# A change to a kernel

A Trainium2 kernel in raw Bass. Each change is traced through the code before it is run; then its result is given, and at the end why.

## The inputs

From the reference program:

~~~python
D_MODEL = 1024
BATCH = 1
SEQ = 512
DEPTH = 1
CHUNK = 64
N_META = 16
D_MIX = D_MODEL
HEAD_DIM = 64
LRU_WIDTH = D_MIX // 4
LRU_HEADS = LRU_WIDTH // HEAD_DIM
CONV_A = 4
LRU_C = 8.0
FOX_WIDTH = D_MIX // 2
FOX_HEADS = FOX_WIDTH // HEAD_DIM
Q_BLOCK = 128
RWKV_WIDTH = D_MIX - LRU_WIDTH - FOX_WIDTH
RWKV_HEADS = RWKV_WIDTH // HEAD_DIM
W_RANK = 64
A_RANK = 64
G_RANK = 128
V_RANK = 32
GN_EPS = 64e-5
A_COLS = 2 * LRU_WIDTH
B_COLS = 3 * FOX_WIDTH + FOX_HEADS
C_COLS = 3 * RWKV_WIDTH + W_RANK + A_RANK + G_RANK
D_IN = A_COLS + B_COLS + C_COLS
C_SPLITS = (RWKV_WIDTH, 2 * RWKV_WIDTH, 3 * RWKV_WIDTH, 3 * RWKV_WIDTH + W_RANK, 3 * RWKV_WIDTH + W_RANK + A_RANK)
D_FF = 2816
CONV_F = 3
EPS = 1e-6
DEPTH_2 = 2
GRID_W = 64
CTX_LEN = 256
A_Q_HEADS = 8
A_KV_HEADS = 2
A_GROUP = A_Q_HEADS // A_KV_HEADS
A_WINDOW = 128
A_BLOCK = 128
B_HEADS = 4
NA_ROWS = 8
NA_COLS = 16
C_CHANNELS = 256
C_CONV_WIDTH = 31
A_Q_W = A_Q_HEADS * HEAD_DIM
A_KV_W = A_KV_HEADS * HEAD_DIM
def setup_inputs(seed=0):
    out = dict(first_inputs(seed))
    for name, value in second_inputs(seed + 1).items():
        if name != "x":
            out[name + "_2"] = value
    return out
def setup_inputs(seed=0):
    import zlib
    import numpy as np
    out = dict(_drawn_inputs(seed))
    spreads = {}
    factors = {'lru_gate_a_b': 29.652,
     'lru_gate_x_b': 8.0,
     'rwkv_w_up': 8.0,
     'rwkv_ln_b': 5.088,
     'ctx_2': 7.267,
     'c_ctx_2': 2.995,
     'b_mod_2': 8.0,
     'a_sink_2': 42.024,
     'nat_bias_2': 64.0,
     'conv_b_2': 8.0,
     'conv_ln_g_2': 22.104,
     'conv_ln_b_2': 53.144}
    for name, (base, spread) in spreads.items():
        noise = np.random.default_rng([zlib.crc32(name.encode()), seed]).standard_normal(out[name].shape)
        drawn = base * np.exp(spread * noise) if base else spread * noise
        out[name] = jnp.asarray(drawn.astype(out[name].dtype))
    for name, factor in factors.items():
        out[name] = (out[name] * factor).astype(out[name].dtype)
    return out
~~~

## The kernel

This version passes the check below. Parts that the changes do not touch are left out, as marked.

~~~python
import collections
from contextlib import ExitStack
import numpy as np
import concourse.bass as bass
from concourse import mybir
F32 = mybir.dt.float32
ALU = mybir.AluOpType
ACT = mybir.ActivationFunctionType
AX = mybir.AxisListType
P = 128
D = 1024
KD = D // P
# ... lines 13 to 24 left out
D_FF = 2816
FT = D_FF // P
# ... lines 27 to 100 left out
    both = ("ident", "ones", "fold")
# ... lines 102 to 112 left out
CONSTS = constants()
# ... lines 114 to 130 left out
N_IN, N_OUT, N_UP, N_DOWN = 12, 4, FT, FT // 2
# ... lines 132 to 138 left out
        self.sem, self.base = sem, 0
    def of(self, n):
        return self.base + n
# ... lines 142 to 145 left out
        self.eng, self.sem, self.n = eng, sem, 0
# ... lines 147 to 157 left out
class Stream:
    def __init__(self, ring, loaded, chunks, slots):
# ... lines 160 to 163 left out
        self.issued = self.taken = 0
# ... lines 165 to 167 left out
        self.before, self.turn = [], []
# ... lines 169 to 173 left out
    def take(self):
        self.taken += 1
        return self.taken - 1
# ... lines 177 to 188 left out
    def issue(self, sp):
        for dst, src in self.ahead:
            sp.dma_start(dst, src).then_inc(self.loads, 16)
        self.ahead = []
        while self.issued < self.limit:
            n, before = self.issued, self.before[self.issued]
            if self.slots[n] not in self.home:
                break
            if before is not None:
                if before not in self.freed_by:
                    break
                sp.wait_ge(*self.freed_by[before])
            elif self.slots[n] in self.clear:
                sp.wait_ge(*self.clear[self.slots[n]])
            sp.dma_start(self.slot(n), self.chunks[n]).then_inc(self.landed(n)[0], 16)
# ... lines 204 to 209 stand in the diff
        n = min(width - at, BANK - (off + at) % BANK)
        out.append((at, n))
        at += n
    return out
def products(k, groups, evacuate, beside=None):
    nc = k.nc
    ready, free_v, free_s = k.sig["product"], k.sig["taken_v"], k.sig["taken_s"]
    places = groups[0]["places"]
    def turn(i):
        return i // 2 + 1
    with nc.Block() as block:
        @block.tensor
        def _(pe):
            for i, g in enumerate(groups):
                for n in g.get("needs", ()):
# ... lines 225 to 316 left out
def attention(k, pairs, prob, before=None):
# ... lines 318 to 323 left out
    with ExitStack() as ctx:
# ... lines 325 to 329 left out
        S = [k.psf[:, 2 * BANK * h:2 * BANK * (h + 1)] for h in range(2)]
# ... lines 331 to 335 left out
        with nc.Block() as block:
            @block.tensor
            def _(pe):
# ... lines 339 to 355 left out
                    for h in range(2):
                        pe.wait_ge(probs.sem, probs.of(2 * i + h + 1))
                        for t, (col, _) in enumerate(u["tiles"]):
                            mm = pe.transpose(T[0:u["turn"], h * nt + t, 0:n], prob[i % NB][0:n, h, col:col + u["turn"]],
                                              k.c("ident")[0:n, 0:n])
                    mm.then_inc(turned.sem, 1)
                def mix(i):
                    u = pairs[i]
                    n, nt = u["n"], len(u["tiles"])
                    if i >= 1:
                        pe.wait_ge(out_taken.sem, out_taken.of(i))
                    pe.wait_ge(pt_ready.sem, pt_ready.of(i + 1))
                    for t, (_, kn) in enumerate(u["tiles"]):
                        for h in range(2):
                            mm = pe.matmul(O[HD * h:HD * h + HD, 0:n], u["values"][h][t], probT[0:kn, i % 2, h * nt + t, 0:n],
# ... lines 371 to 377 stand in the diff
                    turn(i)
                    if i >= 1:
                        mix(i - 1)
                mix(N - 1)
            @block.vector
            def _(dve):
                steps = k.steps(dve, "v")
                def row_min(i):
                    u = pairs[i]
                    n, b = u["n"], prob[i % NB]
                    if u.get("before"):
                        u["before"](dve, steps)
                    if i >= NB:
                        dve.wait_ge(turned.sem, turned.of(i - NB + 1))
                    if u["sink"] is not None:
# ... lines 393 to 468 left out
def first_norm(k, xt, hT, dram, tables):
    nc, c1 = k.nc, k.c1
    ps = k.ps
# ... lines 472 to 474 left out
    const, const1, cols1 = tables
# ... lines 476 to 565 left out
def first_block(k):
    nc = k.nc
    stream, c1 = k.stream, k.c1
    with ExitStack() as outer:
        hT = k.hT
        with ExitStack() as ctx:
# ... lines 572 to 577 left out
            first_norm(k, xt, hT, k.dram, k.tables)
# ... lines 579 to 613 left out
def mixer_inputs(k, sb, hT, OT, G, bonusT, kap, bet, kti, rho, bend, kend, vv, Wend, forget):
    nc, c1, c, stream = k.nc, k.c1, k.c, k.stream
    ps = k.ps
    sg_ = k.sig
    ready, taken = sg_["product"], sg_["taken_s"]
    shifted, activated, summed, read_s, read_v = (sg_[n] for n in ("tokens_shifted", "low", "made", "moved", "taken_v"))
# ... lines 620 to 653 left out
        bank = 4 + 2 * (j % 2)
        return ps[:, bank:bank + 2, 0:HALF1]
    with nc.Block() as block:
        @block.tensor
        def _(pe):
            def project(i):
# ... lines 660 to 662 left out
                if i >= 2:
                    pe.wait_ge(taken.sem, taken.of(i - 1))
# ... lines 665 to 671 left out
                elif kind == "v":
# ... lines 673 to 689 left out
            def product(j, lhsT, rhs):
                if 2 <= j < 10:
                    pe.wait_ge(read_s.sem, read_s.of(j - 1))
                elif 10 <= j < 12:
                    pe.wait_ge(read_v.sem, read_v.of(j - 9))
                elif j >= 12:
# ... lines 696 to 701 left out
            for i in range(len(jobs)):
# ... lines 703 to 707 left out
                elif i == 3:
                    for g in range(2):
                        product(2 + g, up[HD:P, g * P:(g + 1) * P], at_)
                elif i == 4:
# ... lines 712 to 714 left out
                elif i == 6:
# ... lines 716 to 718 left out
                elif i == 12:
# ... lines 720 to 722 left out
                elif i == 14:
# ... lines 724 to 728 left out
        def _(act):
            steps = k.steps(act, "s")
            def evacuate(i):
# ... lines 732 to 737 left out
                elif kind == "xa":
                    y = act.activation(halves(xa[:, x, PAD:]), src, ACT.Identity)
                elif kind == "ya":
                    y = act.activation(halves(ya[:, x, :]), src, ACT.Gelu_apprx_tanh)
                elif kind == "forget":
                    y = act.activation(halves(f0), src[0:FOX_HEADS], ACT.Identity, bias=c1("fox_f_bias", 0)[0:FOX_HEADS])
                else:
# ... lines 745 to 754 left out
                    elif kind == "v":
# ... lines 756 to 760 left out
                y.then_inc(taken.sem, 1)
                if i >= FIRST_STORE:
                    act.wait_ge(taken.sem, taken.of(i + 1))
                    store(i - FIRST_STORE)
            def store(m):
# ... lines 766 to 772 left out
                elif kind == "v":
# ... lines 774 to 789 left out
            for i in range(len(jobs)):
# ... lines 791 to 796 left out
                elif i == 2:
                    for g in range(2):
                        read(g, sg[:, g, :], ACT.Sigmoid, bias=c1("rwkv_w0", g))
                elif i == 3:
                    for g in range(2):
                        read(2 + g, a[:, g, :], ACT.Sigmoid, bias=c1("rwkv_a0", g))
                elif i == 4:
# ... lines 804 to 808 left out
                elif i == 5:
# ... lines 810 to 812 left out
                elif i == 6:
# ... lines 814 to 816 left out
                elif i == FORGET:
# ... lines 818 to 821 left out
                elif i == 14:
# ... lines 823 to 826 left out
                elif i == 16:
# ... lines 828 to 831 left out
                elif i == 20:
# ... lines 833 to 835 left out
            act.wait_ge(taken.sem, taken.of(len(jobs)))
        @block.vector
        def _(dve):
            steps = k.steps(dve, "v")
            def shift(i):
                t = ORDER[i]
                x = pc[:, t, 1:T1 + 1]
                dve.wait_ge(taken.sem, taken.of(i + 1))
# ... lines 844 to 898 left out
            dve.wait_ge(taken.sem, taken.of(10))
# ... lines 900 to 909 left out
            dve.wait_ge(taken.sem, taken.of(FORGET + 1))
# ... lines 911 to 947 left out
    for s in (ready, taken):
# ... lines 949 to 960 left out
def delta_tiles(k, sb, OT, kap, bet, kti, rho, bend, kend, vv, Wend, modulation, decay):
    nc, c = k.nc, k.c
    ps = k.ps
# ... lines 964 to 978 left out
    made, moved, lifted, widened = (k.sig[n] for n in ("made", "moved", "lifted", "widened"))
# ... lines 980 to 1101 left out
    S = len(lists[0])
# ... lines 1103 to 1113 left out
    copied, folded = k.sig["copied"], k.sig["folded"]
    with nc.Block() as block:
        @block.tensor
        def _(pe):
            def stage(t, s):
                if s >= 1:
                    pe.wait_ge(moved.sem, moved.of(at(t, s - 1)))
                    pe.wait_ge(lifted.sem, lifted.of(at_act(t, s - 1)))
                elif t >= 1:
                    pe.wait_ge(moved.sem, moved.of(at(t - 1, S - 1)))
# ... lines 1124 to 1127 left out
            def link(i):
# ... lines 1129 to 1131 left out
                if ch == 0:
                    pe.wait_ge(moved.sem, moved.of(at(t, S - 1)))
# ... lines 1134 to 1151 left out
            for n, (t, s, i) in enumerate(slots):
# ... lines 1153 to 1157 left out
                if batch < BATCHES and j < BATCH:
                    chunk = BATCH * batch + j
                    if chunk == 0:
                        pe.wait_ge(copied.sem, copied.of(1))
                    elif j == 0:
# ... lines 1163 to 1165 left out
                elif batch < BATCHES:
                    pe.wait_ge(copied.sem, copied.of(batch + 2))
                    modulation.fold(pe, rows, ps[:, MOD, :]).then_inc(folded.sem, 1)
        @block.vector
        def _(dve):
# ... lines 1171 to 1175 left out
            for n, (t, s, i) in enumerate(slots):
                if t is not None:
# ... lines 1178 to 1180 left out
                    steps.tell(moved.sem)
# ... lines 1182 to 1199 left out
        def _(act):
            steps = k.steps(act, "s")
            def expand(t):
# ... lines 1203 to 1205 left out
                act.wait_ge(moved.sem, moved.of(at(t, 0)))
# ... lines 1207 to 1212 left out
            steps.tell(copied.sem)
            for n, (t, s, i) in enumerate(slots):
# ... lines 1215 to 1220 left out
                if batch < BATCHES and j == BATCH - 1:
# ... lines 1222 to 1224 left out
                    act.copy(rows[:, :], ps[:, MOD, 0:2 * P]).then_inc(copied.sem, 1)
                if t is not None and s == 0:
                    expand(t)
            act.wait_ge(copied.sem, copied.of(BATCHES + 1))
# ... lines 1229 to 1235 left out
    for x in (made, moved):
# ... lines 1237 to 1244 left out
    copied.close(BATCHES + 1)
    for x in (folded, collected):
        x.close(BATCHES)
def group_norm(k, sb, OT, bonusT, G):
    nc, c, c1, ps = k.nc, k.c, k.c1, k.ps
# ... lines 1250 to 1252 left out
    made, moved, rooted, turned_over, spread, loads = (k.sig[n] for n in ("made", "moved", "rooted", "fine", "product", "load"))
    SUMS = 4
    def spread_sums(g):
        return ps[:, 2 * g:2 * g + 2, 0:HALF1]
    with nc.Block() as block:
        @block.tensor
        def _(pe):
            for g in range(2):
                for h in range(2):
                    mm = pe.matmul(ps[:, 2 * g + h, 0:HALF1], c("head_ones"), OT[:, g, h * HALF1:(h + 1) * HALF1], start=True,
                                   stop=True, skip_group_check=True)
                mm.then_inc(made.sem, 1)
            for g in range(2):
                pe.wait_ge(moved.sem, moved.of(g + 1))
                for h in range(2):
                    b = 32 * (2 * g + h)
# ... lines 1269 to 1274 stand in the diff
                    b = slice(32 * (2 * g + h), 32 * (2 * g + h) + 32)
# ... lines 1276 to 1281 stand in the diff
            steps(act.activation(eps[:, 1:2], k.one, ACT.Sqrt))
            act.wait_ge(moved.sem, moved.of(2))
            act.wait_ge(made.sem, made.of(3))
            act.activation(root[:, :], ps[:, SUMS, 0:HALF1], ACT.Sqrt, scale=1.0 / HD, bias=eps[:, 0:1]).then_inc(rooted.sem, 1)
        @block.vector
        def _(dve):
            steps = k.steps(dve, "v")
            steps.free(dve.memset(eps[:, 0:1], GN_EPS))
            for g in range(2):
                x = OT[:, g, :]
                dve.wait_ge(made.sem, made.of(g + 1))
                steps(dve.scalar_tensor_tensor(halves(x), spread_sums(g), -1.0 / HD, halves(x), ALU.mult, ALU.add))
                dve.tensor_tensor(sq[:, g, :], x, x, ALU.mult).then_inc(moved.sem, 1)
            dve.wait_ge(rooted.sem, rooted.of(1))
            dve.reciprocal(root[:, :], root[:, :]).then_inc(turned_over.sem, 1)
            for g in range(2):
# ... lines 1298 to 1308 left out
    for s in (moved, spread):
# ... lines 1310 to 1343 left out
def mix_out(k, sb, mixT, OT, hT):
    nc, c, c1, ps, psf, stream = k.nc, k.c, k.c1, k.ps, k.psf, k.stream
# ... lines 1346 to 1357 left out
    made, copied, taken, rooted, summed = (k.sig[n] for n in ("made", "low", "taken_v", "rooted", "added"))
    rescaled, normed, turned, moved_v, moved_s = (k.sig[n] for n in ("fine", "normed", "turned", "moved", "taken_s"))
# ... lines 1360 to 1365 left out
    def bank_of(e):
# ... lines 1367 to 1369 left out
    with nc.Block() as block:
        @block.tensor
        def _(pe):
            def project(e):
                at, n, j = tiles[e]
                if e >= 3:
                    pe.wait_ge(taken.sem, taken.of(e - 1))
                for half in range(2):
                    for c_ in range(KD):
                        mm = pe.matmul(ps[0:n, bank_of(e) + half, :], lhs(c_, at, n), weights(half, c_), start=c_ == 0,
                                       stop=c_ == KD - 1, skip_group_check=True)
                mm.then_inc(made.sem, 1)
            def turn(e):
                n = tiles[e][1]
                pe.wait_ge(normed.sem, normed.of(e + 1))
                if e == 1:
                    pe.wait_ge(taken.sem, taken.of(1))
# ... lines 1387 to 1397 left out
                    q = 32 * (c_ % 4)
                    mm = pe.matmul(ps[q:q + 32, 6 + half, :], lhs(c_, 0, 32), weights(half, c_), start=c_ < 4, stop=c_ >= 4,
                                   skip_group_check=True)
            mm.then_inc(made.sem, 1)
            pe.wait_ge(copied.sem, copied.of(1))
            for half in range(2):
                mm = pe.matmul(ps[0:SEEN, 4 + half, :], c("fold")[:, N_META - SEEN:N_META], part[:, half, :], start=True, stop=True,
                               skip_group_check=True)
            mm.then_inc(made.sem, 1)
            project(1)
            project(2)
            turn(0)
            turn(1)
            project(3)
            turn(2)
            project(4)
# ... lines 1414 to 1419 stand in the diff
            steps = k.steps(act, "s")
            def root(which, e, src):
                n = tiles[e][1]
                q = ssq[0:n, which, e:e + 1]
                steps(act.activation(junk[0:n, :], src, ACT.Square, accum_out=q))
                act.activation(q, q, ACT.Sqrt, scale=1.0 / D, bias=eps[0:n, :]).then_inc(rooted.sem, 1)
            def norm(e):
                n, j = tiles[e][1], tiles[e][2]
                act.wait_ge(made.sem, made.of(e + 2))
                root(0, e, psf[0:n, bank_of(e) * BANK:(bank_of(e) + 2) * BANK])
                act.wait_ge(summed.sem, summed.of(e + 1))
                root(1, e, y[0:n, j, :])
                act.wait_ge(rescaled.sem, rescaled.of(e + 1))
                if e >= 2:
                    act.wait_ge(turned.sem, turned.of(e - 1))
# ... lines 1435 to 1445 left out
            steps.tell(copied.sem)
# ... lines 1447 to 1457 left out
        def _(dve):
# ... lines 1459 to 1463 left out
            def add(e):
# ... lines 1465 to 1467 left out
                src = psf[0:n, bank_of(e) * BANK:(bank_of(e) + 2) * BANK]
                steps(dve.scalar_tensor_tensor(scaled[0:n, e % 2, :], src, q, row[0:n, :], ALU.mult, ALU.mult))
                dve.sem_inc(taken.sem, 1)
# ... lines 1471 to 1495 left out
    copied.close(1)
    rooted.close(2 * E)
    for s in (taken, summed, rescaled, normed, turned, moved_v, moved_s):
        s.close(E)
def feed_forward(k, hT):
    with ExitStack() as ctx:
        actT = k.alloc(ctx)("actT", [P, FT, SEQ])
# ... lines 1503 to 1506 left out
def feed_down(k, sb, actT):
    nc, c, ps, psf, stream = k.nc, k.c, k.ps, k.psf, k.stream
# ... lines 1509 to 1520 left out
    ready, done, taken, rooted, meant, rooted2 = (k.sig[n] for n in ("product", "made", "taken_v", "rooted", "meant2", "rooted2"))
    shifted, normed, turned, moved_v, moved_s = (k.sig[n] for n in ("shifted", "normed", "turned", "moved", "taken_s"))
# ... lines 1523 to 1529 left out
    bank_of = {4: 0, 0: 2, 5: 0, 1: 4, 2: 2, 3: 0}
    with nc.Block() as block:
        @block.tensor
        def _(pe):
            def add(cc, kk, j):
                s = stream.slot(chunks[cc]).rearrange("p (k c) -> p k c", k=2)
                f = 2 * cc + kk
                for half in range(2):
                    mm = pe.matmul(ps[:, 2 * j + half, :], actT[:, f, P * j:P * j + P], s[:, kk, half * BANK:(half + 1) * BANK],
                                   start=f == 0, stop=f == FT - 1, skip_group_check=True)
# ... lines 1540 to 1547 left out
            def turn(t):
                pe.wait_ge(normed.sem, normed.of(nth[t] + 1))
                for c_ in range(KD):
                    mm = pe.transpose(ps[:, bank_of[t] + c_ // 4, (c_ % 4) * P:(c_ % 4 + 1) * P], u[:, t, c_ * P:(c_ + 1) * P],
                                      c("ident"))
                mm.then_inc(turned.sem, 1)
            def moved(n):
# ... lines 1555 to 1562 left out
                stream.freed(chunks[cc], ready.sem, ready.of(cc + 1))
            end(0)
            end(1)
            pe.wait_ge(taken.sem, taken.of(1))
            turn(4)
            end(2)
            pe.wait_ge(taken.sem, taken.of(2))
            turn(0)
            moved(1)
            turn(5)
            end(3)
            for cc in late:
                stream.freed(chunks[cc], done.sem, done.of(NTL))
            pe.wait_ge(taken.sem, taken.of(3))
            turn(1)
# ... lines 1578 to 1583 stand in the diff
            steps = k.steps(act, "s")
            def root(j):
                act.wait_ge(done.sem, done.of(j + 1))
                q = ssq[:, j:j + 1]
                steps(act.activation(junk[:, :], psf[:, D * j:D * j + D], ACT.Square, accum_out=q))
                act.activation(q, q, ACT.Sqrt, scale=1.0 / D, bias=eps[:, 0:1]).then_inc(rooted.sem, 1)
            def norm(t):
                act.wait_ge(meant.sem, meant.of(nth[t] + 1))
                act.activation(rstd[:, t:t + 1], mv[:, t, 1:2], ACT.Sqrt, bias=eps[:, 1:2]).then_inc(rooted2.sem, 1)
                act.wait_ge(shifted.sem, shifted.of(nth[t] + 1))
                act.activation(u[:, t, :], y[:, t, :], ACT.Identity, scale=rstd[:, t:t + 1],
                               bias=shift[:, t:t + 1]).then_inc(normed.sem, 1)
            def move(t):
                act.wait_ge(turned.sem, turned.of(turns.index(t) + 1))
                w = int(t >= NTL)
                for c_ in range(4, KD):
                    steps.free(act.activation(uT[:, c_, P * t:P * t + P], ps[:, bank_of[t] + 1, (c_ - 4) * P:(c_ - 3) * P],
# ... lines 1601 to 1621 left out
        def _(dve):
# ... lines 1623 to 1633 left out
            def add(j):
# ... lines 1635 to 1638 left out
                dve.sem_inc(taken.sem, 1)
                steps(dve.tensor_tensor(y[:, j, :], scaled[:, j % 2, :], y[:, j, :], ALU.add))
            def move(t):
                dve.wait_ge(turned.sem, turned.of(turns.index(t) + 1))
                w = int(t >= NTL)
                for c_ in range(4):
                    steps.free(dve.tensor_scalar(uT[:, c_, P * t:P * t + P], ps[:, bank_of[t], c_ * P:(c_ + 1) * P],
# ... lines 1646 to 1675 left out
    for s in (done, taken, rooted):
# ... lines 1677 to 1679 left out
def feed_up(k, sb, hT, actT):
# ... lines 1681 to 1686 left out
    ready, copied, conved, gelued, mixed = (k.sig[x] for x in ("product", "taken_s", "fine", "low", "taken_v"))
    with nc.Block() as block:
        @block.tensor
        def _(pe):
            for j in range(FT):
                n = k.stream.take()
                k.stream.wait(pe, n)
                if j >= 2:
                    pe.wait_ge(copied.sem, copied.of(j - 1))
                for gv in range(2):
                    w = column_chunk(k, n, gv)
                    for c_ in range(KD):
                        for h in range(2):
                            mm = pe.matmul(k.ps[:, 4 * (j % 2) + 2 * gv + h, 0:HALF], w(c_),
                                           hT[:, c_, FIRST + h * HALF:FIRST + (h + 1) * HALF], start=c_ == 0, stop=c_ == KD - 1,
# ... lines 1702 to 1707 stand in the diff
            def gelu(j):
                act.wait_ge(conved.sem, conved.of(j + 1))
                g = conv[:, j % 2, 0, :]
                act.activation(g, g, ACT.Gelu_apprx_tanh).then_inc(gelued.sem, 1)
            for j in range(FT):
                act.wait_ge(ready.sem, ready.of(j + 1))
                if j >= 2:
                    act.wait_ge(conved.sem, conved.of(j - 1))
                for gv in range(2):
                    b = 4 * (j % 2) + 2 * gv
                    steps.free(act.copy(halves(raw[:, j % 2, gv, :]), k.ps[:, b:b + 2, 0:HALF]))
                steps.tell(copied.sem)
                if j >= 1:
                    gelu(j - 1)
            gelu(FT - 1)
            act.wait_ge(gelued.sem, gelued.of(FT))
        @block.vector
        def _(dve):
# ... lines 1726 to 1730 left out
            for j in range(FT):
                dve.wait_ge(copied.sem, copied.of(j + 1))
                if j >= 2:
                    dve.wait_ge(mixed.sem, mixed.of(j - 1))
                for tap in range(3):
                    for gv in range(2):
                        x = raw[:, j % 2, gv, tap:tap + SEQ]
                        y = conv[:, j % 2, gv, :]
                        cw = c1("ffn_conv", tap * 2 * FT + gv * FT + j)
# ... lines 1740 to 1747 left out
            mix(FT - 1)
            dve.wait_ge(mixed.sem, mixed.of(FT))
# ... lines 1750 to 1752 left out
    for s in (ready, copied, conved, gelued, mixed):
        s.close(FT)
# ... lines 1755 to 1774 left out
def norm_tiles(k, nt, x, residual=None, summed=None, to_next=None, store=None, keep=None, back=None):
    nc, sg = k.nc, k.sig
    ready, taken, meant, rooted = sg["product"], sg["taken_v"], sg["meant"], sg["rooted"]
    meant2, rooted2, normed, made, moved = sg["meant2"], sg["rooted2"], sg["normed"], sg["made"], sg["moved"]
    stored = sg["stored"]
    products_, grow, gb = residual or (None, None, None)
    total, gb, placed = summed or (x, gb, None)
    PLACES = 2 if to_next else 4
    def sum_of(t):
        return k.psf[:, D * (t % PLACES):D * (t % PLACES) + D] if placed else total[:, t, :]
# ... lines 1785 to 1787 left out
    with ExitStack() as ctx:
# ... lines 1789 to 1800 left out
        with nc.Block() as block:
            @block.tensor
            def _(pe):
                for t in range(nt + 2):
                    for half in range(2):
                        if placed and t < nt:
                            if half == 0 and t >= PLACES:
                                pe.wait_ge(taken.sem, taken.of(t - PLACES + 1))
                            if half == 0 and back:
                                pe.wait_ge(back[t].sem, back[t].of(16))
                            bank = k.ps[:, 2 * (t % PLACES) + half, :]
                            pe.matmul(bank, k.c("ident"), half_of(total[:, t, :], half), start=True, stop=False, skip_group_check=True)
                            placed(pe, t, half, bank).then_inc(ready.sem, 1)
                        elif products_ and t < nt:
                            i = 2 * t + half
                            if i >= 4:
                                pe.wait_ge(taken.sem, taken.of(i - 3))
# ... lines 1818 to 1823 stand in the diff
                            for c_ in range(KD):
                                mm = pe.transpose(k.ps[:, 4 + 2 * (s % 2) + c_ // 4, (c_ % 4) * P:(c_ % 4 + 1) * P],
                                                  u[:, s, c_ * P:(c_ + 1) * P], k.c("ident"))
                            mm.then_inc(made.sem, 1)
            @block.vector
            def _(dve):
                steps = k.steps(dve, "v")
                def combine(t, half):
                    if placed:
                        dve.wait_ge(ready.sem, ready.of(2 * t + half + 1))
                    elif products_:
                        w, i = int(t >= NTL), 2 * t + half
                        dve.wait_ge(ready.sem, ready.of(i + 1))
                        xh = half_of(x[:, t, :], half)
                        steps(dve.tensor_tensor(tmp[:, half, :], k.ps[:, i % 4, :], half_of(grow[:, w, :], half), ALU.mult))
                        dve.sem_inc(taken.sem, 1)
# ... lines 1840 to 1854 left out
                for t in range(nt + 1):
# ... lines 1856 to 1858 left out
                    if s >= 0:
                        if first:
# ... lines 1861 to 1863 left out
                            if placed:
                                dve.sem_inc(taken.sem, 1)
# ... lines 1866 to 1887 left out
            def _(act):
                steps = k.steps(act, "s")
                for t in range(nt + 2):
# ... lines 1891 to 1903 left out
                    if to_next and t >= 2:
# ... lines 1905 to 1910 left out
                        steps.tell(moved.sem)
# ... lines 1912 to 1928 left out
    if placed or products_:
        ready.close(2 * nt)
        taken.close(nt if placed else 2 * nt)
# ... lines 1932 to 1936 left out
    if to_next:
        for s in (meant2, rooted2, shifted, made, moved):
            s.close(nt)
def last_norm(k, nt, x, total, gb, placed):
    nc, sg = k.nc, k.sig
    ready, totalled, meant, rooted, normed, stored, loads = (sg[n] for n in ("product", "squared", "meant", "rooted", "normed", "stored", "load"))
    with ExitStack() as ctx:
# ... lines 1944 to 1948 left out
        with nc.Block() as block:
            @block.tensor
            def _(pe):
                for t in range(nt):
                    for half in range(2):
# ... lines 1954 to 1956 left out
                        mm = placed(pe, t, half, bank)
# ... lines 1958 to 1997 left out
def gate_rows(k, sb, l, mod, nw):
    nc, c = k.nc, k.c
    made, moved, loads = k.sig["made"], k.sig["moved"], k.sig["load"]
# ... lines 2001 to 2004 left out
    with nc.Block() as block:
# ... lines 2006 to 2012 left out
        def _(dve):
            steps = k.steps(dve, "v")
            for i, (w, c_) in enumerate(todo):
# ... lines 2016 to 2018 left out
                dve.tensor_tensor(diag[:, i % 2, :, :], c("ident").unsqueeze(1).to_broadcast([P, 4, P]), gate,
                                  ALU.mult).then_inc(moved.sem, 1)
# ... lines 2021 to 2025 left out
        def _(pe):
            for i in range(len(todo)):
                pe.wait_ge(moved.sem, moved.of(i + 1))
# ... lines 2029 to 2031 left out
    moved.close(len(todo))
    loads.close(32)
    return grow, gb
def layer(k, l, x, mod, a, b):
# ... lines 2036 to 2041 left out
    with ExitStack() as outer:
        z = k.alloc(outer)("z", [P, 2, conv_width(nq)])
        with ExitStack() as inner:
# ... lines 2045 to 2061 left out
            with ExitStack() as scope:
                sbs = k.alloc(scope)
                near = sbs("near", [P, NB // 2, BIAS_ROWS, GRID_W])
                tables = sbs("tables", [P, CONSTS[3][0].shape[1]])
                k.at.update({n: (tables, v) for n, v in CONSTS[3][1].items()})
                raw = [near[:, 0], near[:, 1], far[:, 0], far[:, 1]]
                k.stream.ahead = bias_loads(k, l, raw) + [(tables[:, :], k.dram["const3"])]
# ... lines 2069 to 2085 left out
    with ExitStack() as inner:
# ... lines 2087 to 2089 left out
        with ExitStack() as scope:
            placed = experts(k, k.alloc(scope), l, x, mod, ntq, moe, u, mixT)
            if last:
                last_norm(k, ntq, x, moe, gb, placed)
            else:
                norm_tiles(k, ntq, x, summed=(moe, gb, placed), to_next=(moe, by_channel_tile(b), k.mod[:, l + 1], 0), back=k.back)
# ... lines 2096 to 2101 left out
def project2(k, sb, uT, nq, qa, ka, qb, kb, va, vb, cin, pad, z, zt, raw, bias, tmp):
    nc, c, c2, stream = k.nc, k.c, k.c2, k.stream
    ps, psf = k.ps, k.psf
    ready, taken, loads = k.sig["product"], k.sig["taken_s"], k.sig["load"]
# ... lines 2106 to 2126 left out
    with nc.Block() as block:
        @block.tensor
        def _(pe):
            def project(i):
# ... lines 2131 to 2133 left out
                if i >= 2:
                    pe.wait_ge(taken.sem, taken.of(i - 1))
# ... lines 2136 to 2150 left out
            def rotate(r):
# ... lines 2152 to 2155 left out
                pe.wait_ge(taken.sem, taken.of(4 + r + 1))
# ... lines 2157 to 2169 left out
            def flip(h):
                if h == 0:
                    pe.wait_ge(z_done.sem, z_done.of(1))
                elif h == 1:
# ... lines 2174 to 2181 left out
            for i in range(len(jobs)):
# ... lines 2183 to 2185 left out
                elif i == QB:
                    rotate(1)
                    turn_z()
                elif i == QB + 1:
                    rotate(2)
                elif i == KB:
                    turn_back()
                    rotate(3)
                elif i == KB + 1:
                    rotate(4)
                elif VB <= i < VB + NB:
                    flip(i - VB)
        @block.scalar
        def _(act):
            steps = k.steps(act, "s")
            def evacuate(i):
# ... lines 2202 to 2213 left out
                x.then_inc(taken.sem, 1)
            for i in range(len(jobs)):
# ... lines 2216 to 2219 left out
                elif i == KB:
# ... lines 2221 to 2229 left out
        def _(dve):
# ... lines 2231 to 2238 left out
            dve.wait_ge(taken.sem, taken.of(4))
# ... lines 2240 to 2284 left out
    taken.close(len(jobs))
# ... lines 2286 to 2343 left out
def project_out(k, mixT, z, ntq):
    chunks = [k.stream.take() for _ in range(N_OUT2)]
    ready = k.sig["product"]
    def products_(pe, t, half, bank):
# ... lines 2348 to 2359 left out
    return products_
PAIR_CHUNKS = 24
def experts(k, sb, l, x, mod, ntq, moe, u, uT):
    nc, c, c2 = k.nc, k.c, k.c2
    ps, psf = k.ps, k.psf
    stream = k.stream
    PAIRS = N_EXP // 2
# ... lines 2367 to 2371 left out
    GB, UB, CG, CU, MISC = 0, 2, 4, 5, 6
# ... lines 2373 to 2393 left out
    if G:
# ... lines 2395 to 2397 left out
        table = sb("table", [P, NT2, PAIRS, 3])
# ... lines 2399 to 2415 left out
    with nc.Block() as block:
        @block.tensor
        def _(pe):
            def listing(n, m, at, lhs, lo, tiles, cols, first=0):
                for t in range(tiles):
                    mm = pe.matmul(ps[first:first + m, MISC + 1, at:at + cols], lhs(t), table[:, lo + t, n, 3 - cols:3],
# ... lines 2422 to 2502 left out
                                      gatC[:, i // 2, i % 2, :, :, :].rearrange("p a h s -> p (a h s)"), c("ident"))
                mm.then_inc(gtr.sem, 1)
            def turn_hidden(n, part):
                pe.wait_ge(hid.sem, hid.of(PARTS * n + part + 1))
                for c_ in range(KD if part == 0 else KD // 2):
                    bank = GB + c_ // 4 if part == 0 else CG
                    src = (hidL if part == 0 else hidC)[:, c_ * P:(c_ + 1) * P]
                    mm = pe.transpose(ps[:, bank, (c_ % 4) * P:(c_ % 4 + 1) * P], src, c("ident"))
                mm.then_inc(htr.sem, 1)
            def scatter(n):
                for i in range(N_SC):
                    if n >= 1 or i >= 2:
                        pe.wait_ge(added.sem, added.of(N_SC * n + i - 1))
                    t, half = i // 2, i % 2
                    pe.matmul(ps[:, MISC + half, :], gtL[:, n % 2, t, :], yeL[:, half * BANK:(half + 1) * BANK], start=True, stop=True,
# ... lines 2518 to 2523 stand in the diff
                gather(0)
            for n in range(PAIRS):
                xs = (lambda c_, par: xsL[:, c_, par, :], lambda c_, par: xsC[:, c_, par, :])
                ht = (lambda c_, par: htL[:, c_, par * HD:(par + 1) * HD],
                      lambda c_, par: htC[:, c_ % 4, HD * par + CAP_C * (c_ // 4):HD * par + CAP_C * (c_ // 4) + CAP_C])
                def context_taken():
                    pe.wait_ge(hts.sem, hts.of(PARTS * (n + 1)))
                    if n < LAST:
                        pe.wait_ge(xs_.sem, xs_.of(PARTS * (n + 2)))
                pe.wait_ge(xs_.sem, xs_.of(PARTS * (n + 1)))
                matrix(n, 0, GB, CG, *xs)
                if G and n == 0:
                    list_targets(0)
                pe.wait_ge(yes.sem, yes.of(PARTS * n))
                matrix(n, 1, UB, CU, *xs, before_context=(lambda: list_slots(1)) if G and n == 0 else None)
# ... lines 2539 to 2564 left out
        def _(dve):
            steps = k.steps(dve, "v")
            def is_slot(out, table, n, lo, hi, cap):
                t = table[:, lo:hi, 2 * n:2 * n + 2].unsqueeze(3).to_broadcast([P, hi - lo, 2, cap])
# ... lines 2569 to 2573 left out
            def choose(n):
# ... lines 2575 to 2577 left out
                elif n >= 1:
# ... lines 2579 to 2650 left out
            if G:
                steps.free(dve.tensor_copy(table[:, :, :, 0:2], aff[:, :, :].rearrange("p t (n a) -> p t n a", a=2)))
                steps.free(dve.tensor_copy(table[:, :, :, 2], c("token").unsqueeze(2).to_broadcast([P, NT2, PAIRS])))
# ... lines 2654 to 2686 left out
        def _(act):
# ... lines 2688 to 2697 left out
            for n in range(PAIRS):
                act.wait_ge(used.sem, used.of(PAIR_CHUNKS * n + 8))
                act.activation(hidL[:, :], psf[:, GB * BANK:(GB + 2) * BANK], ACT.Silu).then_inc(silu.sem, 1)
# ... lines 2701 to 2709 left out
                act.copy(htL[:, :, :], psf[:, GB * BANK:(GB + 2) * BANK].rearrange("p (k s) -> p k s", k=KD)).then_inc(hts.sem, 1)
# ... lines 2711 to 2772 left out
    def placed(pe, t, half, bank):
# ... lines 2774 to 2777 left out
    return placed
def route(k, sb, spare, uT, aff, pos, ntq, x, mod, moe, growL, growC):
    nc, c, c2 = k.nc, k.c, k.c2
    made, moved, low = k.sig["made"], k.sig["moved"], k.sig["low"]
    ps = k.ps
# ... lines 2783 to 2798 left out
    with nc.Block() as block:
        @block.tensor
        def _(pe):
# ... lines 2802 to 2807 left out
            pe.wait_ge(halved.sem, halved.of(2))
            for t in range(ntq):
                mm = pe.matmul(ps[:, 3, t * N_EXP:(t + 1) * N_EXP], part[:, t * P:(t + 1) * P], c("fold")[:, 0:N_EXP], start=True,
                               stop=True, skip_group_check=True)
            mm.then_inc(made.sem, 1)
            def gate_row(i):
                pe.wait_ge(row_diag.sem, row_diag.of(i + 1))
                out = row_of(i)[1]
                pe.matmul(out, c("ones")[:, 0:out.shape[0]], diag[:, i % 2, :, :].rearrange("p a q -> p (a q)"), start=True,
                          stop=True, skip_group_check=True).then_inc(row_made.sem, 1)
            for i in range(2):
                gate_row(i)
            pe.wait_ge(moved.sem, moved.of(1))
            for t, rows, at in places:
                mm = pe.matmul(ps[rows, 1, at:at + P], aff[:, t, :], c("ident"), start=True, stop=True, skip_group_check=True)
# ... lines 2823 to 2828 stand in the diff
            mm.then_inc(made.sem, 1)
        @block.scalar
        def _(act):
            steps = k.steps(act, "s")
            def gate_row(i):
                w, h = row_jobs[i]
                if i >= 2:
                    act.wait_ge(row_made.sem, row_made.of(i - 1))
                for q in range(4):
                    g = 5 * KD + 4 * h + q
                    steps.free(act.activation(diag[:, i % 2, q, :], c("ident"), ACT.Identity, scale=mod[:, g, w:w + 1]))
                steps.tell(row_diag.sem)
            gate_row(0)
            act.wait_ge(made.sem, made.of(1))
            act.copy(part[:, 0:half], ps[:, 0, 0:half]).then_inc(halved.sem, 1)
# ... lines 2844 to 2862 left out
        def _(dve):
# ... lines 2864 to 2881 left out
            steps.tell(moved.sem)
# ... lines 2883 to 2896 left out
            dve.sem_inc(moved.sem, 1)
# ... lines 2898 to 2908 left out
    moved.close(2)
# ... lines 2910 to 2912 left out
SIGNALS = ["product", "taken_v", "taken_s", "load", "squared", "rooted", "meant", "meant2", "rooted2", "shifted", "normed", "scores", "row_max", "exp", "probs",
           "turned", "pt", "out", "out_taken", "low", "fine", "fin2", "made", "moved", "flipped", "stored",
           "multiplied", "used", "choice", "xs", "gatd", "gtr", "gts", "silu", "hid", "htr", "hts", "yes", "scat",
           "added", "kept", "row_made", "row_diag", "halved", "listed", "indexed", "fetched", "begun", "gains_in", "tables_in", "eps_set", "summed", "targeted", "weighed", "latents_done", "xs_turned", "rotated", "rot_taken", "filtered", "z_turned", "z_meant", "z_rooted", "z_normed",
           "z_back", "z_done", "tokens_shifted", "conved", "forgot", "logged", "scaled", "tanhed", "doubled", "lru_done", "lifted", "widened", "chained", "stepped", "collected", "copied", "folded", "flip_taken"]
# ... lines 2918 to 2939 left out
def program(nc, dram, out):
    k = Kernel()
    k.nc, k.dram, k.out = nc, dram, out
    with ExitStack() as ctx:
        k.ctx = ctx
        k.uid = 0
        def alloc(scope):
            def sb(name, shape, dt=F32):
                k.uid += 1
                return scope.enter_context(nc.sbuf_tensor(f"{name}_{k.uid}", shape, dt))
# ... lines 2950 to 2952 left out
        k.ps = ctx.enter_context(nc.psum_tensor("ps", [P, 8, BANK], F32))
        k.psf = k.ps[:, :, :].rearrange("p b c -> p (b c)")
        k.sig = {n: Signal(ctx.enter_context(nc.semaphore(n))) for n in SIGNALS}
        done = {w: Steps(None, ctx.enter_context(nc.semaphore("steps_" + w))) for w in ("v", "s", "g")}
# ... lines 2957 to 2988 left out
        both = sb("both", [P, max(hT.stop, tokens.stop)])
# ... lines 2990 to 2999 left out
        k.tables = const, const1, cols1
# ... lines 3001 to 3025 left out
def lay_out(i):
# ... lines 3027 to 3032 left out
    up = a["ffn_up"][0].reshape(KD, P, 2, FT, P).transpose(3, 1, 0, 2, 4).reshape(FT, P, CHUNK)
    down = a["ffn_down"][0].reshape(FT // 2, 2, P, D).transpose(0, 2, 1, 3).reshape(FT // 2, P, CHUNK)
# ... lines 3035 to 3073 left out
    sent.update(w2=np.concatenate(w2), w_mod=np.concatenate([column_chunks(w) for w in a["w_mod_2"]]), cols2=np.stack(cols2), rows2=np.stack(rows2), bias=bias,
                ctx=a["ctx_2"][0].reshape(2, P, D).transpose(1, 0, 2),
                w_exp=expert_chunks(a["w_gate_2"], a["w_up_2"], a["w_down_2"]))
# ... lines 3077 to 3090 left out
~~~

## The check

Each version is built for the chip and then run in the instruction-level simulator with its race detector on. The run must end, and the outputs must be finite and agree with the reference within bounds. A version can fail by a data race, a semaphore race, a deadlock, NaN or inf, wrong values, a read of memory that it has not written, or a refusal by the build. The simulator fills memory that was never written with NaN and refuses most reads of bytes that still belong to an earlier tile.

## Change 1, to the kernel above

~~~diff
--- before.py
+++ after.py
@@ -204,6 +204,10 @@
             self.issued += 1
 class Kernel:
     pass
+def keep_busy(k, pe, bank, n):
+    table = k.tables[0]
+    for _ in range(n):
+        pe.matmul(k.ps[:, bank, 0:2 * P], table[:, 0:P], table[:, 0:2 * P], start=True, stop=True, skip_group_check=True)
 def split(off, width):
     out, at = [], 0
     while at < width:
@@ -371,7 +375,9 @@
                                            start=t == 0, stop=t == nt - 1, skip_group_check=True)
                     mm.then_inc(out_ready.sem, 1)
                 score(0)
+                keep_busy(k, pe, 7, 3)
                 score(1)
+                keep_busy(k, pe, 7, 3)
                 for i in range(N):
                     if i + 2 < N:
                         score(i + 2)
@@ -1269,6 +1275,7 @@
                     mm = pe.matmul(ps[b:b + 32, SUMS, 0:HALF1], c("head_ones")[:, 0:P:4], sq[:, g, h * HALF1:(h + 1) * HALF1],
                                    start=True, stop=True, skip_group_check=True)
             mm.then_inc(made.sem, 1)
+            keep_busy(k, pe, SUMS + 1, 4)
             pe.wait_ge(turned_over.sem, turned_over.of(1))
             for g in range(2):
                 for h in range(2):
@@ -1276,6 +1283,7 @@
                     mm = pe.matmul(ps[:, 2 * g + h, 0:HALF1], c("head_mean")[b, :], root[b, :], start=True, stop=True,
                                    skip_group_check=True)
                 mm.then_inc(spread.sem, 1)
+            keep_busy(k, pe, SUMS + 1, 8)
         @block.scalar
         def _(act):
             steps = k.steps(act, "s")
@@ -1414,6 +1422,7 @@
             for n in chunks:
                 stream.freed(n, made.sem, made.of(E + 1))
             turn(3)
+            keep_busy(k, pe, 0, 10)
             turn(4)
         @block.scalar
         def _(act):
@@ -1578,6 +1587,7 @@
             moved(2)
             turn(2)
             moved(3)
+            keep_busy(k, pe, bank_of[3], 10)
             turn(3)
         @block.scalar
         def _(act):
@@ -1702,6 +1712,8 @@
                                            skip_group_check=True)
                 mm.then_inc(ready.sem, 1)
                 k.stream.freed(n, ready.sem, ready.of(j + 1))
+            pe.wait_ge(copied.sem, copied.of(FT - 1))
+            keep_busy(k, pe, 4 * (FT % 2), 12)
         @block.scalar
         def _(act):
             steps = k.steps(act, "s")
@@ -1818,6 +1830,13 @@
                             products_(pe, t, half, k.ps[:, i % 4, :]).then_inc(ready.sem, 1)
                         if half == 0 and to_next and t >= 2:
                             s = t - 2
+                            if t >= nt and products_:
+                                pe.wait_ge(taken.sem, taken.of(2 * nt - 3))
+                                keep_busy(k, pe, (2 * nt - 4) % 4, 6)
+                            elif placed and t >= 3:
+                                if s >= 2:
+                                    pe.wait_ge(moved.sem, moved.of(s - 1))
+                                keep_busy(k, pe, 4 + 2 * (s % 2), 4)
                             pe.wait_ge(normed.sem, normed.of(s + 1))
                             if s >= 2:
                                 pe.wait_ge(moved.sem, moved.of(s - 1))
@@ -2518,6 +2537,7 @@
                               skip_group_check=True).then_inc(scat.sem, 1)
             if G:
                 list_sources(0)
+                keep_busy(k, pe, GB, 13)
                 turn_latents(0)
                 turn_context(0)
             else:
@@ -2823,6 +2843,7 @@
             mm.then_inc(made.sem, 1)
             for i in range(2, len(row_jobs)):
                 gate_row(i)
+            keep_busy(k, pe, 2, 26)
             pe.wait_ge(moved.sem, moved.of(2))
             for t, rows, at in places:
                 mm = pe.transpose(ps[:, 0 if t < NTL else 2, t * N_EXP:(t + 1) * N_EXP], work[rows, at:at + P], c("ident")[rows, rows])
~~~

### Trace

1. The hunks, in order.
 - `keep_busy` is new: `n` matmuls with lhsT `table[:, 0:P]` and rhs `table[:, 0:2*P]` into `k.ps[:, bank, 0:256]`, start and stop both set, with no increment.
 - `attention`: bank 7, 3 matmuls after `score(0)` and 3 after `score(1)`.
 - `group_norm`: bank 5, 4 and then 8.
 - `mix_out`: bank 0, 10, between `turn(3)` and `turn(4)`.
 - `feed_down`: bank `bank_of[3]` = 0, 10, after `moved(3)`.
 - `feed_up`: a wait `copied.of(FT - 1)`, then bank 0, 12.
 - `norm_tiles`: in the products case a wait on `taken` and 6 matmuls; in the placed case an earlier wait on `moved` and 4.
 - `experts`: bank GB = 0, 13.
 - `route`: bank 2, 26, before `moved.of(2)`.

2. Operands of `keep_busy`. `k.tables = const, const1, cols1` makes `tables[0]` the `const` table. `both = ("ident", "ones", "fold")` and the later uses of `k.c("ident")` and `c("fold")` in both halves of the program point to a table that lives throughout. `ident` and `ones` alone plausibly give 256 columns; the exact layout is left out. The output is 256 fp32, or 1 KiB, inside one 2 KiB bank. SBUF to PSUM is legal for TensorE, and K = M = 128. `first_norm(k, xt, hT, k.dram, k.tables)` takes the tables before any changed block; its loads are left out. The table is only read here, so reads beside other reads conflict with nothing.

3. What a stray matmul can damage: the Trainium skill's PSUM page says that a `first_mm` matmul clears the bits of the whole bank on the quadrants written, and that two engines in one bank and quadrant collide. So each bank must have no open group and no live reader, even outside columns 0 to 255. PE against PE is in order: the same page states that MATMULs start and complete in program order. No stray matmul uses a smaller row tile.

4. `attention`, bank 7. `S` covers banks 0 to 3: `2 * BANK * h` for h = 0, 1. The two calls stand before any `turn` or `mix`, so no `T` or `O` data of this block exists yet. If `O` or `T` occupies bank 7, its readers wait for `out_ready` or `turned`, which are incremented by later PE instructions. Those later products start with `t == 0` or are transposes, so they overwrite. The preceding block's readers are behind the block's end. The `before` hooks are not printed.

5. `group_norm`, bank 5. The sums occupy `2*g + h` = 0 to 3 and `SUMS` = 4. ACT reads bank 4 and DVE reads `spread_sums`, banks 0 to 3. Does anyone read bank 5? No printed line does. The first call follows `made` and precedes `turned_over`; the last follows `spread`.

6. `mix_out`, bank 0. The tile numbers are 0 to 4. The fold writes banks 4 and 5 for tile 0, and the partial product uses 6 and 7. `project(1)` and `project(2)` run without a wait, so they likely use two other pairs, 0/1 and 2/3. `project(3)` waits `taken.of(2)`, so tile 3 reuses tile 1's pair; `project(4)` waits `taken.of(3)`, so tile 4 reuses tile 2's. The body of `bank_of` is left out. Is bank 0 tile 3's or tile 4's? With 1 in 0/1 and 2 in 2/3, bank 0 belongs to tile 3. With the opposite assignment the stray writes would strike tile 4's product while ACT or DVE may read it. The printed lines do not decide it.

7. The tile 3 case, followed through. `turn(3)` waits `normed.of(4)`. On ACT, `norm(3)` first does `root(0, 3, psf...)`, whose Square is passed through `steps`, then waits `summed.of(4)`. On DVE, `add(3)` reads the PSUM source, then performs `dve.sem_inc(taken.sem, 1)` before its further work. Normed at 4 therefore implies that both readers of tile 3 are finished. Under the natural order the ten matmuls are closed by the wait inside `turn(3)`.

8. `feed_down`, bank 0. The order of turns is 4, 0, 5, 1, 2, 3, with banks 0, 2, 0, 4, 2, 0. Products of tile j lie in 2j and 2j+1. `moved(3)` covers the third turn, tile 5, the last user of banks 0 and 1. `turn(5)` itself comes after `moved(1)`. All groups have stopped by `end(3)`. The calls follow `moved(3)`, and `turn(3)` then overwrites the bank. That wait closes it.

9. `feed_up`. FT = 22. Trip j = 0 uses banks 0 to 3, j = 1 uses 4 to 7, j = 20 uses 0 to 3, j = 21 uses 4 to 7. `4 * (22 % 2)` = 0. `steps.tell(copied.sem)` gives one increment per j after both copies, so `copied.of(21)` means that j = 20 was evacuated. ACT may still be reading banks 4 to 7 for j = 21, which is another set. ACT reaches 21 after `conved.of(19)`, which depends on nothing in the new matmuls, so there is no cycle. The `close(FT)` total is unchanged.

10. `norm_tiles`, products case. At t = nt and nt+1, PE waits `taken.of(2*nt - 3)`, meaning index i = 2nt-4 has been combined. For nt = 4: i = 4, value 5, bank 0. Indices in bank 0 are 0 and 4; the next would be 8 = 2nt, which never exists. For nt = 6: i = 8, value 9, bank 0 again. DVE reads 2nt-3 to 2nt-1 in banks 1, 2, 3. All products were issued by t = nt-1, so DVE can reach the value. No hang.

11. `norm_tiles`, placed case. `PLACES` = 2 puts sums in banks 0 to 3. At t = 3, s = 1: bank 6, which this block has not used. At t = 4, s = 2: waits `moved.of(1)`, then bank 4, last used by s = 0. At t = nt+1, s = nt-1: waits `moved.of(nt - 2)`, so tile s-2, of the same parity as s, is moved. This is the wait the transpose already makes. Does taking it before `normed` make a cycle? The move of s-2 needs `made` for s-2, incremented two trips earlier, so no. The half groups are in banks 0 to 3, outside the zero region.

12. `experts`, bank 0. On PE the call follows only `list_sources(0)`; `listing` writes `MISC + 1` = 7. ACT's first printed read of GB waits for `used`, and the turns fill their banks later. No earlier instruction of this block leaves data in bank 0.

13. `route`, bank 2. The `halved.of(2)` wait closes any reader of the partial logits. Logits are in bank 3 and `places` products in bank 1. `row_of` is left out; PE's gate rows have no wait for release, so their outputs need separate banks, and the later transposes write bank 2 after `moved.of(2)`. A row output there would need an early evacuation; nothing printed shows that.

14. Weighing. No count changes, no new wait lacks its increment, and every printed bank reuse has its last reader ordered. The riskiest access is bank 0 in `mix_out`, closed by `normed.of(4)` in `turn(3)` provided `bank_of(3)` is 0; `route` bank 2 comes next. The forecast is a pass, with the remaining doubt on those unseen bank maps.

Verdict before the run: it passes the check (chance of passing: 82 in 100).

### Result

The version passed the check. It also gave the right result on a Trainium2 chip.

## Why change 1 passed

A near version failed with a data race:

~~~text
PsumBankConflict: PSUM bank conflict (core 0): PE WRITE(ps) and the earlier Activation READ(ps) both use PSUM bank 4, partitions 0-31, and nothing orders them: the earlier instruction is Activation instruction #764 and engine PE is only synchronized with Activation instructions through #760.
Prior Instruction I-12992 : ACT Activation out=[dt.float32@tokens_b_58_set+2304:[[6144, 128], [1, 128]]] in=[dt.float32@ps_set+2432:[[4096, 128], [1, 128]], dt.float32@mod_3_set+102:[[192, 128], [1, 1]], dt.float32@mod_3_set+118:[[192, 128], [1, 1]], 0] func=ActivationFunctionType.Identity  update:S[steps_s]++1
[cut]
~~~

From that version to this one:

~~~diff
--- before.py
+++ after.py
@@ -1835,4 +1835,6 @@
                                 keep_busy(k, pe, (2 * nt - 4) % 4, 6)
                             elif placed and t >= 3:
+                                if s >= 2:
+                                    pe.wait_ge(moved.sem, moved.of(s - 1))
                                 keep_busy(k, pe, 4 + 2 * (s % 2), 4)
                             pe.wait_ge(normed.sem, normed.of(s + 1))
~~~

The tightest place is the placed branch of `norm_tiles`. Transposes for tile `s` go to banks `4 + 2 * (s % 2)` and the next one, and ACT moves tile 0's out before `steps.tell(moved.sem)`. At t = 4, s = 2, the new matmuls write bank 4, where tile 0's transposes stood. The added `pe.wait_ge(moved.sem, moved.of(s - 1))` waits for `moved.of(1)`, so tile 0 is out first. At t = 3, s = 1, bank 6 is new to this block and needs no wait.

The near version lacked just that wait. The `pe.wait_ge(moved.sem, ...)` before the transposes stood behind `keep_busy`, too late for it. The message shows PE writing `ps` bank 4 against an ACT read at `ps_set+2432`: 2432 - 4 * 512 = 384, so columns 384 to 511. PE was ordered only through #760, and the read is #764. The stray matmuls write columns 0 to 255, so no bytes overlap with this read, #764. The rule, stated in the message and in the Trainium skill's PSUM page, is per bank and quadrant, not per address. That the failing trip is s = 2 is likely; the message names no tile.

The other printed reuses are held by `copied.of(FT - 1)`, `taken.of(2 * nt - 3)` and `moved(3)`.

The trace in hindsight. The forecast was right. Step 11 decided it: bank 6 at t = 3, bank 4 at t = 4 behind `moved.of(1)`, and no cycle, since `made` for tile s - 2 came two trips before. Steps 2, 6, 7, 12 and 13 leaned on left-out lines: the layout of `const`, `bank_of`, unseen readers of bank 0 and `row_of`. Step 7 closed only the readers of tile 3's sums, not those of transposes, whose banks in `mix_out` are left out. The checker and chip passes settle these doubts for this build: no unordered pair was reported and the results were right. Step 14 ranked `mix_out` riskiest, while the near version broke in `norm_tiles`.

To carry over. When filler matmuls are put before existing waits on TensorE, check that the release of that bank's last reader is waited for before the filler itself, and compare whole banks rather than columns.
